# A change to a kernel

A Trainium2 kernel in Tile. Each change is traced through the code before it is run; then its result is given, and at the end why.

## The inputs

From the reference program:

~~~python
D_MODEL = 1024
BATCH = 1
SEQ = 512
DEPTH = 1
N_HEADS = 16
N_KV_HEADS = 2
GROUP = N_HEADS // N_KV_HEADS
HEAD_DIM = 64
WINDOW = 128
BLOCK = 128
ATTN_SCALE = 1.0 / math.sqrt(HEAD_DIM)
NEG_INF = -1e30
POOL_WINDOWS = (2, 4, 8, 16)
N_POOL_GROUPS = len(POOL_WINDOWS)
POOL_GROUP = 128
POOL_W = N_POOL_GROUPS * POOL_GROUP
Q_W = N_HEADS * HEAD_DIM
KV_W = N_KV_HEADS * HEAD_DIM
IN_W = Q_W + 2 * KV_W + POOL_W + 2 * D_MODEL
SPLITS = (Q_W, Q_W + KV_W, Q_W + 2 * KV_W, Q_W + 2 * KV_W + POOL_W, Q_W + 2 * KV_W + POOL_W + D_MODEL)
PEER_HEADS = 8
N_KEYS = 128
N_EXPERTS = N_KEYS * N_KEYS
D_KEY = 256
D_HALF = D_KEY // 2
PEER_TOPK = 16
PEER_CHUNK = 128
EPS = 1e-5
kernel_name = 'hybrid_swa_pool_peer_block'
_drawn_inputs = setup_inputs
def setup_inputs(seed: int = 0) -> dict:
    key = jax.random.key(seed)
    ks = jax.random.split(key, 16)
    f32 = jnp.float32
    L = DEPTH
    nrm = lambda k, shape, std: jax.random.normal(k, shape, f32) * std
    return {
        'x': jax.random.normal(ks[0], (BATCH, SEQ, D_MODEL), f32),
        'ln_mix_g': 1.0 + nrm(ks[1], (L, D_MODEL), 0.05),
        'w_in': nrm(ks[2], (L, D_MODEL, IN_W), D_MODEL ** -0.5),
        'b_in': nrm(ks[3], (L, IN_W), 0.02),
        'attn_sinks': nrm(ks[4], (L, N_HEADS), 0.5),
        'w_attn_up': nrm(ks[5], (L, Q_W, D_MODEL), Q_W ** -0.5),
        'w_pool_grp': nrm(ks[6], (L, N_POOL_GROUPS, POOL_GROUP, POOL_GROUP), POOL_GROUP ** -0.5),
        'pool_scale': 1.0 + nrm(ks[7], (L, POOL_W), 0.1),
        'w_pool_up': nrm(ks[8], (L, POOL_W, D_MODEL), POOL_W ** -0.5),
        'w_o': nrm(ks[9], (L, D_MODEL, D_MODEL), D_MODEL ** -0.5),
        'ln_ffn_g': 1.0 + nrm(ks[10], (L, D_MODEL), 0.05),
        'w_query': nrm(ks[11], (L, D_MODEL, PEER_HEADS * D_KEY), D_MODEL ** -0.5),
        'sub_keys': nrm(ks[12], (L, PEER_HEADS, 2, N_KEYS, D_HALF), D_HALF ** -0.5),
        'u_experts': nrm(ks[13], (L, N_EXPERTS, D_MODEL), D_MODEL ** -0.5),
        'v_experts': nrm(ks[14], (L, N_EXPERTS, D_MODEL), PEER_HEADS ** -0.5),
        'ln_final_g': 1.0 + nrm(ks[15], (D_MODEL,), 0.05),
    }
def setup_inputs(seed=0):
    import zlib
    import numpy as np
    out = dict(_drawn_inputs(seed))
    spreads = {}
    factors = {'b_in': 2.749, 'attn_sinks': 8.0}
    for name, (base, spread) in spreads.items():
        noise = np.random.default_rng([zlib.crc32(name.encode()), seed]).standard_normal(out[name].shape)
        drawn = base * np.exp(spread * noise) if base else spread * noise
        out[name] = __import__('jax').numpy.asarray(drawn.astype(out[name].dtype))
    for name, factor in factors.items():
        out[name] = (out[name] * factor).astype(out[name].dtype)
    return out
~~~

## The kernel

This version passes the check below. Parts that the changes do not touch are left out, as marked.

~~~python
from contextlib import ExitStack
import numpy as np
import concourse.bass as bass
import concourse.bacc as bacc
import concourse.tile as tile
from concourse import mybir
from concourse.bass_utils import run_bass_kernel_spmd
from concourse.masks import make_identity
F32 = mybir.dt.float32
F32R = mybir.dt.float32r
I32 = mybir.dt.int32
U32 = mybir.dt.uint32
AF = mybir.ActivationFunctionType
ALU = mybir.AluOpType
AX = mybir.AxisListType
P = 128
D = 1024
KD = D // P
SEQ = 512
NBLK = SEQ // P
TQ = 256
HEADS = 16
NEG = -1e30
WINDOWS = (2, 4, 8, 16)
PH = 8
TOPK = 16
NKEY = 128
SEGS = ((0, 1, 16, 0), (1, 1, 8, 16), (2, 1, 5, 24), (3, 1, 4, 29), (4, 1, 3, 33), (5, 3, 2, 36), (8, 8, 1, 42))
NCAND = 50
FEW = ((0, 1, 8, 0, 0), (1, 1, 4, 16, 8), (2, 1, 2, 24, 12), (3, 1, 2, 29, 14), (4, 1, 1, 33, 16), (5, 1, 1, 36, 17),
       (6, 1, 1, 38, 18), (7, 1, 1, 40, 19))
NFEW = 20
EPS = 1e-5
LOW = -3e38
GB = 0
LB = 1
VB = 2
NV = 2
TU = SEQ - P
NT = TU // P
TD = NV * P
TG = 16
NG = TD // TG
AJ = 4
NI = 8
R_A = 3.8
LAG = 8
T_Z, T_A, T_O, T_W, T_S = 7.0, 0.5, 2.0, 1.2, 0.0
BEHIND = 3
HP = 400
U_S = 4
LOOK = 2
KEEP = 4
HELD = (42, 50)
SC = 1.4
RAW, ROWS, WB = 3, 5, 3
class Layer:
    def __init__(self, ctx, tc, a):
        self.ctx, self.tc, self.nc, self.a = ctx, tc, tc.nc, a
        nc = self.nc
        self.c = self.pool("const", 1)
        self.s = self.pool("small", 2)
        self.w = self.pool("wstream", 2)
        self.rows = self.pool("rows", ROWS, side="right", reuse_waits="tile")
        self.work, self.owed = [], 0.0
        self.xs = ExitStack()
        self.x = self.xs.enter_context(tc.tile_pool(name="xpair", bufs=1, side="right"))
        c = self.c
        self.ident = c.tile([P, P], F32, name="ident")
        make_identity(nc, self.ident)
        self.eps = c.tile([P, 1], F32, name="eps")
        nc.vector.memset(self.eps, EPS)
        nc.scalar.activation(self.s.tile([P, 1], F32, name="sd"), self.eps, AF.Sqrt)
        self.hg = c.tile([P, D], F32, name="hg")
        self.natg = c.tile([P, D], F32, name="natg")
        self.svg = c.tile([P, 16, TOPK], F32, name="svg")
        self.sig = c.tile([P, 16, TOPK], U32, name="sig")
        self.eig = c.tile([P, P], I32, name="eig")
        self.gwg = c.tile([P, P], F32, name="gwg")
        self.hspill = nc.dram_tensor("hspill", (NBLK - 1, P, D), F32, kind="Internal").ap()
        self.ahead = nc.dram_tensor("ahead", (NKEY, P, TD), F32, kind="Internal").ap()
        self.late = nc.dram_tensor("late", (NKEY * P * P, 1), F32, kind="Internal").ap()
        self.spill = nc.dram_tensor("spill", (NG, P, NKEY, TG), F32, kind="Internal").ap()
    def consts(self):
        a = self.a
        self.pscale = self.const("pscale", a["pool_scale"], [P, 4])
        self.wgrp = self.const("wgrp", a["w_pool_grp"], [P, 4, P])
        self.icnt = self.const("icnt", a["icnt"].partition_broadcast(P), [P, 4, 16])
        self.fewpos = self.const("fewpos", a["fewpos"].partition_broadcast(P), [P, NFEW])
        self.iota = self.const("iota", a["iota"].partition_broadcast(P), [P, P])
        self.tok = self.c.tile([P, 1], I32, name="tok")
        self.nc.sync.dma_start(out=self.tok, in_=a["tok"])
    def pool(self, name, bufs, **kw):
        return self.ctx.enter_context(self.tc.tile_pool(name=name, bufs=bufs, **kw))
    def const(self, name, src, shape):
        t = self.c.tile(shape, F32, name=name)
        self.nc.sync.dma_start(out=t, in_=src)
        return t
    def split(self, src, hi, lo):
        self.nc.scalar.copy(hi, src)
        self.low(src, hi, lo)
    def mm3(self, out, l, r, first, last):
        mm = self.nc.tensor.matmul
        mm(out, lhsT=l[0], rhs=r[0], start=first, stop=False)
        mm(out, lhsT=l[0], rhs=r[1], start=False, stop=False)
        mm(out, lhsT=l[1], rhs=r[0], start=False, stop=last)
    def low(self, src, hi, lo):
        self.lowered = self.nc.vector.tensor_tensor(lo, src, hi.bitcast(F32), op=ALU.subtract).ins
    def weights(self, src, late=False):
        raw, hi, lo = (self.w.tile([P, D], t, name="w" + n, tag="w" + n, bufs=b)
                       for n, t, b in (("r", F32, RAW), ("h", F32R, WB), ("l", F32R, WB)))
        self.nc.sync.dma_start(out=raw, in_=src)
        self.nc.scalar.copy(hi, raw)
        if not late:
            self.low(raw, hi, lo)
            return hi, lo
        return (hi, lo), lambda: self.low(raw, hi, lo)
    def plan(self, keys):
        self.keys, self.ready = list(keys), []
    def fetch(self, name, i, look=LOOK):
        while self.keys and len(self.ready) <= look:
            n, j = self.keys.pop(0)
            self.ready.append(((n, j), self.weights(self.a[n][j])))
        key, w = self.ready.pop(0)
        assert key == (name, i)
        return w
    def norm(self, x, g, out):
        nc = self.nc
        ss = self.s.tile([P, 1], F32, name="ss")
        nc.scalar.activation(out, x, AF.Square, accum_out=ss)
        sd = self.s.tile([P, 1], F32, name="sd")
        nc.scalar.activation(sd, ss, AF.Sqrt, bias=self.eps, scale=1.0 / D)
        r = self.s.tile([P, 1], F32, name="r")
        nc.vector.reciprocal(r, sd)
        nc.vector.scalar_tensor_tensor(out, x, r, g, op0=ALU.mult, op1=ALU.mult)
    def transpose_split(self, x, n, hi, lo):
        nc = self.nc
        ps = self.big([P, n, P], "tr")
        for k in range(n):
            nc.tensor.transpose(ps[:, k, :], x[:, k * P:(k + 1) * P], self.ident)
        self.split(ps, hi, lo)
    def pair(self, pool, tag, nt=TU):
        return tuple(pool.tile([P, KD, nt], F32R, name=tag + n, tag=tag + n, bufs=1) for n in "hl")
    def psum(self, ctx, name, nbig):
        self.ps = ctx.enter_context(self.tc.tile_pool(name=name, bufs=1, space=bass.MemoryType.PSUM))
        self.nbig, self.nmm = nbig, 8 - 2 * nbig
    def big(self, shape, name):
        return self.ps.tile(shape, F32, name=name, tag="big", bufs=self.nbig)
    def mm_tile(self, n):
        return self.ps.tile([P, n], F32, name="mm", tag="mm", bufs=self.nmm)
    def project(self, w, x, sl, nk=KD):
        ps = self.mm_tile(sl.stop - sl.start)
        for k in range(nk):
            c = slice(k * P, (k + 1) * P)
            self.mm3(ps, (w[0][:, c], w[1][:, c]), (x[0][:, k, sl], x[1][:, k, sl]), k == 0, k == nk - 1)
        return ps
    def z_block(self, f, xn, dst):
        w = self.fetch("w_in", f)
        ps = self.mm_tile(TU)
        for k in range(KD):
            if k == KD // 2:
                yield 1
            c = slice(k * P, (k + 1) * P)
            self.mm3(ps, (w[0][:, c], w[1][:, c]), (xn[0][:, k, :], xn[1][:, k, :]), k == 0, k == KD - 1)
        self.nc.scalar.activation(dst, ps, AF.Identity, bias=self.b_in[:, f:f + 1])
    def zq(self, mp, qs, xn, f):
        if f % 2 == 0:
            qs[f // 2] = mp.tile([P, 2, TU], F32, name="q", tag="q", bufs=3)
        return self.z_block(f, xn, qs[f // 2][:, f % 2, :])
    def tick(self, amount):
        for w in self.work:
            if not w.done:
                with self.tc.issue_after(self.lowered):
                    w.spend(amount)
                return
    def lead(self, mp, t2, t4, kT, vn, carry, g, prologue, rest, others):
        nc, a = self.nc, self.a
        one = self.m.tile([P, 3, KD, P], F32, name="mh", tag="mh", bufs=1)
        two = self.m.tile([P, 24, P], F32, name="ml", tag="ml", bufs=1)
        xT, att, mT = one[:, 0], one[:, 1], one[:, 2]
        gates, qa = two[:, :16], two[:, 16:]
        yT = mp.tile([P, 4, P], F32, name="yh", tag="yh", bufs=1)
        def raw(src):
            w = self.rows.tile([P, D], F32, name="row", tag="row")
            nc.sync.dma_start(out=w, in_=src)
            return w
        def mm(ps, w, x, nk=KD):
            for k in range(nk):
                nc.tensor.matmul(ps, lhsT=w[:, k * P:(k + 1) * P], rhs=x[:, k, :], start=k == 0, stop=k == nk - 1)
        def z(f, dst, w=None):
            if w is None:
                w = raw(a["w_in"][f])
            ps = self.mm_tile(P)
            mm(ps, w, xT)
            self.copied = nc.scalar.activation(dst, ps, AF.Identity, bias=self.b_in[:, f:f + 1])
        def across(src):
            ps = self.big([P, KD, P], "tr")
            for k in range(KD):
                nc.tensor.transpose(ps[:, k, :], src[:, k * P:(k + 1) * P], self.ident)
            nc.scalar.copy(xT, ps)
        def attended(c, po):
            nc.scalar.copy(att[:, c, :], po)
        def pooled(j, y):
            nc.vector.tensor_copy(yT[:, j, :], y)
# ... lines 205 to 214 left out
        tp = self.mm_tile(P)
# ... lines 216 to 218 left out
        def step():
            for u in list(active):
                if next(u, 0) == 0:
                    active.remove(u)
# ... lines 223 to 261 left out
        ps = self.big([P, 2, 512], "ho")
# ... lines 263 to 270 left out
        subk = mp.tile([P, 16, P], F32, name="sk", tag="sk", bufs=1)
        with self.tc.issue_after(self.exp.ins):
            nc.sync.dma_start(out=subk, in_=a["sub_keys"])
        last = None
        def match(i, qT):
            if i % 4 == 0:
                self.pss = self.mm_tile(4 * P).rearrange("p (i k) -> p i k", i=4)
            nc.tensor.matmul(self.pss[:, i % 4, :], lhsT=qT, rhs=subk[:, i, :], start=True, stop=True)
            if i % 4 == 3:
                sc = t4()[:, :4 * P].rearrange("p (i k) -> p i k", i=4)
                nc.scalar.copy(sc, self.pss)
                r = range(4)
                self.top16([sc[:, j, :] for j in r], [self.svg[:, i - 3 + j, :] for j in r],
                           [self.sig[:, i - 3 + j, :] for j in r])
# ... lines 285 to 294 left out
    def mixing(self, mp, xn):
# ... lines 296 to 307 left out
        def t2():
            return mp.tile([P, TU + 16], F32, name="t2", tag="t2", bufs=7)
        def t4():
            return mp.tile([P, D], F32, name="t4", tag="t4", bufs=4)
        def prologue(j):
            b = j
            if j < NT:
                rows = slice(b * P, (b + 1) * P)
                self.norm(xin[:, b, :], g, nat[:, b, :])
                self.transpose_split(nat[:, b, :], KD, xn[0][:, :, rows], xn[1][:, :, rows])
        def attended(tq):
            return lambda c, po: self.split(po, att[0][:, c, tq], att[1][:, c, tq])
        def pooled(j, y):
            self.split(y, yp[0][:, j, :], yp[1][:, j, :])
        qs = {}
        g = t4()
        self.mask = mp.tile([P, 2 * P], F32, name="mask", bufs=1)
        kT = mp.tile([P, 2, SEQ], F32, name="kT", bufs=1)
        vn = mp.tile([P, NBLK, P], F32, name="vn", bufs=1)
        carry = mp.tile([P, 4, 16], F32, name="carry", bufs=1)
        xin = mp.tile([P, NT, D], F32, name="xin", tag="al")
        nat = mp.tile([P, NT, D], F32, name="xnat", tag="ah")
        nc.sync.dma_start(out=self.hg, in_=a["x"][0, :P, :])
        nc.scalar.dma_start(out=g, in_=a["ln_mix_g"][0].partition_broadcast(P))
        def rest():
            self.b_in = self.const("b_in", a["b_in"], [P, 30])
            self.sinks = self.const("sinks", a["attn_sinks"][0].partition_broadcast(P), [P, HEADS])
            nc.sync.dma_start(out=self.mask, in_=a["mask"])
        def others():
            self.consts()
            for b in range(NT):
                nc.sync.dma_start(out=xin[:, b, :], in_=a["x"][0, (b + 1) * P:(b + 2) * P, :])
        self.lead(mp, t2, t4, kT, vn, carry, g, prologue, rest, others)
        def room():
            t = mp.tile([P, 2048], F32, name="sk", tag="sk", bufs=1)
            at = 0
            def take(n, shape, dt=F32):
                nonlocal at
                size = int(np.prod(shape[1:]))
                v = t[:, at:at + size]
                at += size
                if dt != F32:
                    v = v.bitcast(dt)
                if len(shape) == 3:
                    v = v.rearrange("p (a b) -> p a b", a=shape[1])
                return v
            return take
        def eq(shape):
            v = t4()[:, :int(np.prod(shape[1:]))]
            return v.rearrange("p (a b c) -> p a b c", a=shape[1], b=shape[2])
        self.work = [Background(self.select(room(), eq, self.svg, self.sig, self.eig, self.gwg)),
                     Background(self.gather(self.natg, self.eig, self.gwg))]
        def run(*steps):
            for s in steps:
                for _ in s:
                    pass
# ... lines 364 to 373 left out
        tp = self.mm_tile(TU)
# ... lines 375 to 380 left out
        yp = tuple(mp.tile([P, 4, TU], F32R, name="y" + n, tag="y" + n, bufs=1) for n in "hl")
        gates = {}
        def gate(f):
            gates[f] = t2()[:, :TU]
            return self.z_block(f, xn, gates[f])
        run(self.zq(mp, qs, xn, 1))
        self.tick(T_Z)
        last, pools = None, []
        for n, (kind, f) in enumerate(attend):
# ... lines 390 to 442 left out
    def attention(self, t4, b, quad, q, tq, kT, vn, put):
# ... lines 444 to 453 left out
        def t(n):
            return self.s.tile([P, 2, 2], F32, name=n)
# ... lines 456 to 510 left out
        ps = self.mm_tile(n)
        nc.tensor.matmul(ps, lhsT=self.wgrp[:, g, :], rhs=pl, start=True, stop=True)
        y = t2()[:, :n]
        nc.scalar.activation(y, ps, AF.Copy, scale=self.pscale[:, g:g + 1])
        put(g, y)
    def residual(self, wp, mg, xn2):
        nc = self.nc
        nat = {}
        g = wp.tile([P, D], F32, name="gf")
        nc.scalar.dma_start(out=g, in_=self.a["ln_ffn_g"][0].partition_broadcast(P))
        wo = {0: self.fetch("w_o", 0)}
        def load(k):
            raw = self.w.tile([P, D], F32, name="wr", tag="wr", bufs=RAW)
            nc.sync.dma_start(out=raw, in_=self.a["w_o"][k])
            wo[k] = [wp.tile([P, D], F32R, name=f"wo{z}{k}") for z in "hl"]
            self.split(raw, *wo[k])
        def project(blocks):
            ps = [self.big([P, 2, 512], "ho") for _ in blocks]
            for k in range(KD):
                if k not in wo:
                    load(k)
                self.tick(T_W)
                for j, b in enumerate(blocks):
                    sl = slice((b - 1) * P, b * P)
                    for n in range(2):
                        c = slice(n * 512, (n + 1) * 512)
                        self.mm3(ps[j][:, n, :], (mg[0][:, k, sl], mg[1][:, k, sl]),
                                 (wo[k][0][:, c], wo[k][1][:, c]), k == 0, k == KD - 1)
            for j, b in enumerate(blocks):
                hb = wp.tile([P, D], F32, name="hb", tag="hb", bufs=2)
                nc.sync.dma_start(out=hb, in_=self.a["x"][0, b * P:(b + 1) * P, :])
                nc.vector.tensor_tensor(hb, ps[j].rearrange("p a b -> p (a b)"), hb, op=ALU.add)
                nc.sync.dma_start(out=self.hspill[b - LB], in_=hb)
                nat[b] = wp.tile([P, D], F32, name="nat", tag="nat", bufs=2)
                self.norm(hb, g, nat[b])
        def spread(blocks):
            for b in blocks:
                rows = slice((b - 1) * P, b * P)
                self.transpose_split(nat[b], KD, xn2[0][:, :, rows], xn2[1][:, :, rows])
# ... lines 550 to 552 left out
    def scores(self, xn2, tp, sv, si, subk):
# ... lines 554 to 556 left out
        for i in range(2):
            w = self.weights(self.a["w_query"][i])
            lead[i] = w, self.project(w, xn2, slice(0, TQ))
        def match(i, qT):
            n = i - i % 4
            if i == n:
                pss[n] = [self.big([P, 2, 4, P], "pss") for _ in range(2)]
            for b in range(NT):
                nc.tensor.matmul(pss[n][b // 2][:, b % 2, i - n, :], lhsT=qT[:, b * P:(b + 1) * P], rhs=subk[:, i, :],
                                 start=True, stop=True)
            if i < n + 3:
                return
            for j in range(NT):
                b = LB + j
                sc = tp.tile([P, 4, P], F32, name="sc", tag="sc", bufs=2)
                nc.scalar.copy(sc, pss[n][j // 2][:, j % 2])
                self.top16([sc[:, i, :] for i in r], [sv[b][:, n + i, :] for i in r], [si[b][:, n + i, :] for i in r])
        last = None
        for i in range(16):
            qT = tp.tile([P, TU], F32, name="qT", tag="qT", bufs=2)
            if i in lead:
                w, ps = lead[i]
                nc.scalar.copy(qT[:, :TQ], ps)
                nc.scalar.copy(qT[:, TQ:], self.project(w, xn2, slice(TQ, TU)))
            else:
                nc.scalar.copy(qT, self.project(self.weights(self.a["w_query"][i]), xn2, slice(0, TU)))
            if i:
                match(i - 1, last)
            last = qT
            yield
        match(i, last)
    def top16(self, src, vals, idx):
        v = self.nc.vector
        for s, x in zip(src, vals):
            v.max(x[:, :8], s)
        for s, x, i in zip(src, vals, idx):
            v.max_index(i[:, :8], x[:, :8], s)
        for s, x in zip(src, vals):
            v.match_replace(s, x[:, :8], s, LOW)
        for s, x in zip(src, vals):
            v.max(x[:, 8:], s)
        for s, x, i in zip(src, vals, idx):
            v.max_index(i[:, 8:], x[:, 8:], s)
    def select(self, t, wide, sv, si, ei, g):
        nc = self.nc
        v = nc.vector
        sf = t("sf", [P, 16, TOPK])
        v.tensor_copy(sf, si)
        svp = sv.rearrange("p (h t) k -> p h t k", t=2)
        sfp = sf.rearrange("p (h t) k -> p h t k", t=2)
        v.tensor_scalar(sfp[:, :, 0, :], sfp[:, :, 0, :], float(NKEY), None, op0=ALU.mult)
        cv, ce = t("cv", [P, PH, NCAND]), t("ce", [P, PH, NCAND])
        for src, dst in ((svp, cv), (sfp, ce)):
            for a0, na, n, off in SEGS:
                v.tensor_tensor(dst[:, :, off:off + na * n].rearrange("p h (a b) -> p h a b", a=na),
                                src[:, :, 0, a0:a0 + na].unsqueeze(3).to_broadcast([P, PH, na, n]),
                                src[:, :, 1, :n].unsqueeze(2).to_broadcast([P, PH, na, n]), op=ALU.add)
        fv, fi = t("fv", [P, PH, TOPK]), t("fi", [P, PH, TOPK], U32)
        yield 5 * SC
        for n in range(0, PH, 4):
            r = range(n, n + 4)
            self.top16([cv[:, i, :] for i in r], [fv[:, i, :] for i in r], [fi[:, i, :] for i in r])
            yield 3 * SC
        ff, ef = t("ff", [P, PH, TOPK]), t("ef", [P, PH, TOPK])
        v.tensor_copy(ff, fi)
        g = g.rearrange("p (h k) -> p h k", h=PH)
        v.tensor_tensor(g, fv, fv[:, :, 0:1].to_broadcast([P, PH, TOPK]), op=ALU.subtract)
        few = t("few", [P, PH, NFEW])
        for a0, na, n, off, at in FEW:
            v.tensor_copy(few[:, :, at:at + na * n], ce[:, :, off:off + na * n])
        for k0, k1, nh, pos, cand in ((0, 8, 4, self.fewpos, few), (8, 16, 2, self.iota[:, :NCAND], ce)):
            nk, w = k1 - k0, cand.shape[2]
            for h in range(0, PH, nh):
                if k0 == 8 and h == 0:
                    nc.scalar.activation(g, g, AF.Exp)
                hs, shape = slice(h, h + nh), [P, nh, nk, w]
                eq = wide(shape)
                v.tensor_tensor(eq, pos.unsqueeze(1).unsqueeze(1).to_broadcast(shape),
                                ff[:, hs, k0:k1].unsqueeze(3).to_broadcast(shape), op=ALU.is_equal)
                v.tensor_tensor(eq, eq, cand[:, hs, :].unsqueeze(2).to_broadcast(shape), op=ALU.mult)
                v.reduce_sum(ef[:, hs, k0:k1], eq, axis=AX.X)
                yield (2.2 if k0 == 0 else 2.8) * SC
        v.tensor_copy(ei, ef.rearrange("p h k -> p (h k)"))
        den = t("gden", [P, PH])
        v.reduce_sum(den, g, axis=AX.X)
        v.reciprocal(den, den)
        v.tensor_tensor(g, g, den.unsqueeze(2).to_broadcast([P, PH, TOPK]), op=ALU.mult)
        yield SC
    def indices(self, tp, ei):
        v = self.nc.vector
        ij = tp.tile([P, 2, P], I32, name="ij", tag="ij", bufs=1)
        v.tensor_scalar(ij[:, 0, :], ei, 7, None, op0=ALU.arith_shift_right)
        v.tensor_scalar(ij[:, 1, :], ei, NKEY - 1, None, op0=ALU.bitwise_and)
        jf = tp.tile([P, 2, P], F32, name="jf", tag="jf", bufs=2)
        v.tensor_copy(jf[:, 0, :], ij[:, 0, :])
        v.tensor_scalar(jf[:, 1, :], ij[:, 1, :], -1.0, None, op0=ALU.mult)
        return jf
    def onehot(self, tp, c, jf, g):
        nc = self.nc
        v = nc.vector
        ps = self.mm_tile(3 * P)
        for n, src in enumerate((jf[:, 0, :], jf[:, 1, :], g)):
            nc.tensor.transpose(ps[:, n * P:(n + 1) * P], src, self.ident)
        yield 2
        tr = tp.tile([P, 4, P], F32, name="tr3", tag="tr3", bufs=1)
        v.tensor_copy(tr[:, :3, :].rearrange("p a b -> p (a b)"), ps)
        v.tensor_scalar(tr[:, 3, :], ps[:, 2 * P:], -1.0, None, op0=ALU.mult)
        iob = self.iota.unsqueeze(1).to_broadcast([P, 8, P])
        gs = {}
        def absolute(n):
            u = 8 * n
            ohj = tp.tile([P, 8, P], F32, name="ohj", tag="k4", bufs=4)
            for z in range(8):
                nc.scalar.activation(ohj[:, z, :], self.iota, AF.Abs, bias=tr[:, 1, u + z:u + z + 1])
            return ohj
        def build(n, ohj):
            u = 8 * n
            for z in range(8):
                nc.scalar.activation(ohj[:, z, :], ohj[:, z, :], AF.Relu, bias=tr[:, 2, u + z:u + z + 1],
                                     scale=tr[:, 3, u + z:u + z + 1])
            ohi = tp.tile([P, 8, P], F32, name="ohi", tag="k4", bufs=4)
            v.tensor_tensor(ohi, iob, tr[:, 0, u:u + 8].unsqueeze(2).to_broadcast([P, 8, P]), op=ALU.is_equal)
            return ohj, ohi
        def product(n, ohj, ohi):
            t0 = 8 * n % TG
            if t0 == 0:
                gs[0] = tp.tile([P, NKEY, TG], F32, name="gs", tag="gs", bufs=2)
            pg = self.big([P, 8, P], "pg")
            for z in range(8):
                nc.tensor.matmul(pg[:, z, :], lhsT=ohj[:, z, :], rhs=ohi[:, z, :], start=True, stop=True)
            nc.scalar.copy(gs[0][:, :, t0:t0 + 8].rearrange("p i t -> p t i"), pg)
            if t0 + 8 == TG:
                nc.sync.dma_start(out=self.spill[(c * P + 8 * n) // TG], in_=gs[0])
        last = None
        for n in range(P // 8):
            ohj = absolute(n)
            yield 2.4
            new = build(n, ohj)
            yield 3.2
            if last:
                product(n - 1, *last)
                yield 1.9
            last = new
        product(n, *last)
    def u_part(self, n, w, xn2):
        nc = self.nc
        ps = self.project(w, xn2, slice(0, TU))
        if n % AJ == 0:
            self.a1 = self.ga.tile([P, AJ, P], F32, name="a1", bufs=2)
        nc.scalar.activation(self.a1[:, n % AJ, :], ps[:, :P], AF.Gelu)
        if n % AJ == AJ - 1:
            nc.sync.dma_start(out=self.late.rearrange("(n j t) o -> n j (t o)", j=P, t=P)[n - AJ + 1:n + 1]
                              .rearrange("n j t -> j n t"), in_=self.a1)
        if self.room:
            self.room -= 1
            ga = self.held[n] = self.home.tile([P, TD], F32, name=f"gk{n}", bufs=1)
        else:
            ga = self.ga.tile([P, TD], F32, name="ga", tag="ga", bufs=4)
        nc.scalar.activation(ga, ps[:, P:], AF.Gelu)
        if n not in self.held:
            nc.sync.dma_start(out=self.ahead[n], in_=ga)
    def reload(self, n):
        if n in self.held:
            return self.held.pop(n)
        ga = self.ga.tile([P, TD], F32, name="gar", tag="gar", bufs=3)
        self.nc.sync.dma_start(out=ga, in_=self.ahead[n])
        return ga
    def gate_tile(self, n, q, parts=4):
        b = n // NI
        if q == 0:
            self.gts[b] = self.dp.tile([P, NG, NI, TG], F32, name="gt", tag="gt", bufs=2)
        s = slice(q * NG // parts, (q + 1) * NG // parts)
        self.nc.sync.dma_start(out=self.gts[b][:, s].rearrange("p g i t -> p g (i t)"),
                               in_=self.spill[s, :, n:n + NI, :].rearrange("g p i t -> p g (i t)"))
    def v_mm(self, n, w, v, acc):
        for c in range(NV):
            sl = slice(c * P, (c + 1) * P)
            for i in range(2):
                cl = slice(i * 512, (i + 1) * 512)
                self.mm3(acc[c][:, i, :], (w[0][:, sl], w[1][:, sl]), (v[0][:, cl], v[1][:, cl]),
                         n == 0, n == NKEY - 1)
    def mix(self, m):
        nc, dp, gts = self.nc, self.dp, self.gts
        ga = self.reload(m)
        if 0 < m % NI < 5 and m - m % NI + NI < NKEY:
            self.gate_tile(m - m % NI + NI, m % NI - 1)
        wf, wh, wl = (dp.tile([P, TD], t, name="w" + k, tag="wf" + k)
                      for k, t in (("f", F32), ("h", F32R), ("l", F32R)))
        yield
        nc.vector.tensor_tensor(wf.rearrange("p (g t) -> p g t", t=TG), ga.rearrange("p (g t) -> p g t", t=TG),
                                gts[m // NI][:, :, m % NI, :], op=ALU.mult)
        nc.scalar.copy(wh, wf)
        self.ws[m] = (wh, wl)
        yield
        self.low(wf, wh, wl)
    def v_load(self, m):
        self.vs[m], low = self.weights(self.a["v_experts"][m * P:(m + 1) * P, :], late=True)
        return low
    def open_dense(self):
        self.ws, self.vs, self.gts = {}, {}, {}
        v_low = self.v_load(0)
        for q in range(4):
            self.gate_tile(0, q)
        step = self.mix(0)
        next(step)
        def finish():
            v_low()
            for _ in step:
                pass
        return finish
    def dense(self, acc, fetch):
        rate = PH * TOPK / (NKEY - 3 - LAG)
        for n in range(NKEY):
            m = n + 1
            if m < NKEY:
                step = self.mix(m)
                next(step)
                next(step)
                v_low = self.v_load(m)
                if m >= LAG:
                    fetch.spend(rate)
                next(step, None)
                v_low()
            self.v_mm(n, self.ws.pop(n), self.vs.pop(n), acc)
    def rows_of(self, tab, ei, s):
        t = self.rows.tile([P, D], F32, name="row", tag="row")
        self.nc.gpsimd.indirect_dma_start(out=t, out_offset=None, in_=tab,
                                          in_offset=bass.IndirectOffsetOnAxis(ap=ei[:, s:s + 1], axis=0))
        return t
    def gather_late(self, ei, ea, g, z):
        nc = self.nc
        act = self.dp.tile([P, PH * TOPK], F32, name="act1", bufs=1)
        def elem(s):
            nc.gpsimd.indirect_dma_start(out=act[:, s:s + 1], out_offset=None, in_=self.late,
                                         in_offset=bass.IndirectOffsetOnAxis(ap=ea[:, s:s + 1], axis=0))
        for k in range(TOPK):
            elem(k)
        yield 1
        for h in range(PH):
            hs = slice(h * TOPK, (h + 1) * TOPK)
            nc.vector.tensor_tensor(act[:, hs], act[:, hs], g[:, hs], op=ALU.mult)
            for s in range(h * TOPK, (h + 1) * TOPK):
                if h + 1 < PH:
                    elem(s + TOPK)
                v = self.rows_of(self.a["v_experts"], ei, s)
                nc.vector.scalar_tensor_tensor(z, v, act[:, s:s + 1], z, op0=ALU.mult, op1=ALU.add)
                yield 1
    def gather(self, xn, ei, g):
        nc, a = self.nc, self.a
        act = self.s.tile([P, PH * TOPK], F32, name="act")
        z = self.hg
        lag = TOPK + BEHIND
        def dot(s):
            u = self.rows_of(a["u_experts"], ei, s)
            nc.vector.scalar_tensor_tensor(u, u, 1.0, xn, op0=ALU.mult, op1=ALU.mult, accum_out=act[:, s:s + 1])
        def add(s):
            v = self.rows_of(a["v_experts"], ei, s)
            nc.vector.scalar_tensor_tensor(z, v, act[:, s:s + 1], z, op0=ALU.mult, op1=ALU.add)
# ... lines 815 to 825 left out
    def final(self, b, y, g, acc=None):
        nc = self.nc
        t = self.rows.tile([P, D], F32, name="fin", tag="row")
        ss = self.s.tile([P, 2], F32, name="ssf")
        sd, r = (self.s.tile([P, 1], F32, name=n) for n in ("sdf", "rf"))
        halves = [slice(i * 512, (i + 1) * 512) for i in range(2)]
        for i, c in enumerate(halves):
            if acc is not None:
                nc.vector.tensor_tensor(y[:, c], acc[:, i, :], y[:, c], op=ALU.add)
            nc.scalar.activation(t[:, c], y[:, c], AF.Square, accum_out=ss[:, i:i + 1])
        nc.vector.tensor_tensor(ss[:, :1], ss[:, :1], ss[:, 1:], op=ALU.add)
        nc.scalar.activation(sd, ss[:, :1], AF.Sqrt, bias=self.eps, scale=1.0 / D)
        nc.vector.reciprocal(r, sd)
        for c in halves:
            nc.vector.scalar_tensor_tensor(t[:, c], y[:, c], r, g[:, c], op0=ALU.mult, op1=ALU.mult)
            nc.sync.dma_start(out=self.a["out"][0, b * P:(b + 1) * P, c], in_=t[:, c])
    def run(self):
        nc, tc, a = self.nc, self.tc, self.a
        xn2 = self.pair(self.x, "x")
        with tc.tile_pool(name="merged", bufs=1) as self.m:
            with ExitStack() as ps, tc.tile_pool(name="mixing", bufs=1) as mp:
# ... lines 847 to 849 left out
            with tc.tile_pool(name="wo", bufs=1, reuse_waits="tile") as wp:
                self.residual(wp, mg, xn2)
        fetch = self.work[-1]
        self.ga = self.pool("ga", 2, reuse_waits="tile")
        self.held, self.home, self.room = {}, self.ga, KEEP
        with tc.tile_pool(name="route", bufs=1, side="right", reuse_waits="tile") as tp:
            def pool(b):
                return self.ga if b == LB else tp
            def small(n, shape, dt=F32):
                return tp.tile(shape, dt, name=n, tag=n, bufs=1)
            def wide(shape):
                return tp.tile(shape, F32, name="eq", tag="k4", bufs=4)
            late_blocks = range(LB, NBLK)
            sv = {b: tp.tile([P, 16, TOPK], F32, name=f"sv{b}") for b in late_blocks}
            si = {b: tp.tile([P, 16, TOPK], U32, name=f"si{b}") for b in late_blocks}
            ei = {b: pool(b).tile([P, P], I32, name=f"ei{b}", bufs=1) for b in late_blocks}
            gw = {b: pool(b).tile([P, P], F32, name=f"gw{b}", bufs=1) for b in late_blocks}
            ea = self.ga.tile([P, P], I32, name="ea", bufs=1)
            jf = {}
            def choose(b):
                yield from self.select(small, wide, sv[b], si[b], ei[b], gw[b])
                if b >= VB:
                    jf[b] = self.indices(tp, ei[b])
                else:
                    nc.vector.tensor_scalar(ea, ei[b], 7, None, op0=ALU.logical_shift_left)
                    nc.vector.tensor_tensor(ea, ea, self.tok.to_broadcast([P, P]), op=ALU.bitwise_or)
                yield 1
            def spread(b):
                yield from self.onehot(tp, b - VB, jf[b], gw[b])
            ahead = 0
            def part():
                nonlocal ahead
                with tc.high_priority(HP):
                    w = self.weights(a["u_blocks"][ahead])
                    after = self.lowered
                self.u_part(ahead, w, xn2)
                ahead += 1
                return after
            with tc.tile_pool(name="score", bufs=1, side="right", reuse_waits="tile") as sp:
                subk = sp.tile([P, 16, P], F32, name="subk")
                nc.scalar.dma_start(out=subk, in_=a["sub_keys"])
                for i, _ in enumerate(self.scores(xn2, sp, sv, si, subk)):
                    if i % U_S == U_S - 1:
                        part()
                    self.tick(T_S)
            self.home, self.room = self.pool("held", 1, reuse_waits="tile"), HELD[0]
            bg = Background(choose(2), choose(3), spread(2), choose(LB), spread(3))
            rate = (2 * PH * TOPK - fetch.spent) / (NKEY - ahead - 4)
            while not bg.done:
                after = part()
                with tc.issue_after(after):
                    bg.spend(R_A)
                    fetch.spend(rate)
        self.home, self.room = self.pool("more", 1, reuse_waits="tile"), HELD[1]
        while ahead < NKEY:
            with tc.issue_after(part()):
                fetch.spend(rate)
        fetch.spend(1e9)
        self.xs.close()
        with tc.tile_pool(name="dense", bufs=2, reuse_waits="tile") as self.dp:
            dp = self.dp
            acc = [self.big([P, 2, 512], "acc") for _ in range(NV)]
            gf = dp.tile([P, D], F32, name="gfin", bufs=1)
            nc.sync.dma_start(out=gf, in_=a["ln_final_g"].partition_broadcast(P))
            h1 = dp.tile([P, D], F32, name="h1", bufs=1)
            nc.sync.dma_start(out=h1, in_=self.hspill[0])
            mix = self.open_dense()
            late = Background(self.gather_late(ei[LB], ea, gw[LB], h1))
            late.spend(0.01)
            mix()
            self.final(GB, self.hg, gf)
            with tc.manual_schedule(engines={mybir.EngineType.PE, mybir.EngineType.DVE, mybir.EngineType.Activation, mybir.EngineType.Pool}):
                self.dense(acc, late)
            late.spend(1e9)
            self.final(LB, h1, gf)
            for c in range(NV):
                hb = self.w.tile([P, D], F32, name="hb", tag="wr", bufs=RAW)
                nc.sync.dma_start(out=hb, in_=self.hspill[VB - LB + c])
                self.final(VB + c, hb, gf, acc[c])
class Background:
    def __init__(self, *steps):
        self.queue, self.credit, self.spent = list(steps), 0.0, 0.0
    def add(self, steps):
        self.queue.append(steps)
    @property
    def done(self):
        return not self.queue
    def spend(self, amount):
        self.credit += amount
        while self.credit > 0 and self.queue:
            cost = next(self.queue[0], None)
            if cost is None:
                self.queue.pop(0)
            else:
                self.credit -= cost
                self.spent += cost
def blocks(w):
    k, n = w.shape[0] // P, w.shape[1] // P
    return w.reshape(k, P, n, P).transpose(2, 1, 0, 3).reshape(n, P, k * P)
def kernel(**inputs):
    x = {k: np.asarray(v) for k, v in inputs.items()}
    f = np.float32
    q, c = np.arange(P)[:, None], np.arange(2 * P)[None, :]
    rel = q + P - c
    t = np.arange(16)
    arrays = {
        "x": x["x"],
# ... lines 957 to 969 left out
        "u_experts": x["u_experts"][0],
        "u_blocks": x["u_experts"][0].reshape(NKEY, P, KD, P).transpose(0, 3, 2, 1).reshape(NKEY, P, D),
        "v_experts": x["v_experts"][0],
        "mask": np.where((rel >= 0) & (rel < P), 0.0, NEG).astype(f),
        "icnt": np.array([[1.0 / min(i + 1, w) for i in t] for w in WINDOWS], f),
        "iota": np.arange(P, dtype=f),
        "tok": np.arange(P, dtype=np.int32)[:, None],
        "fewpos": np.concatenate([np.arange(off, off + na * n) for _, na, n, off, _ in FEW]).astype(f),
    }
    arrays = {k: np.ascontiguousarray(v) for k, v in arrays.items()}
    nc = bacc.Bacc("TRN2", target_bir_lowering=False, num_devices=1)
    a = {k: nc.dram_tensor(k, v.shape, mybir.dt.from_np(v.dtype), kind="ExternalInput").ap() for k, v in arrays.items()}
    a["out"] = nc.dram_tensor("out", (1, SEQ, D), F32, kind="ExternalOutput").ap()
# ... lines 983 to 987 left out
~~~

## The check

Each version is built for the chip and then run in the instruction-level simulator with its race detector on. The run must end, and the outputs must be finite and agree with the reference within bounds. A version can fail by a data race, a semaphore race, a deadlock, NaN or inf, wrong values, a read of memory that it has not written, or a refusal by the build. The simulator fills memory that was never written with NaN and refuses most reads of bytes that still belong to an earlier tile. Tile gives a tile its slot at its first write; tiles of one tag take their slots in the order in which the code first writes them, while other ready work may be reordered; a deadlock over slots is found when the kernel is built. The race detector takes semaphore waits and drains, with what follows from them, as order. Queue order serves between TensorE's matmuls and transposes, except in the row-tile case below; on another engine it does not order a compute instruction's write after an earlier compute instruction's read, whatever the distance. It also counts as data races, when nothing orders them, two engines on one PSUM bank and 32-partition quadrant, reads included; two matmuls from different row tiles of one tiling mode into one bank and quadrant; and two Pool instructions in which different Q7 cores both read or both write the same 16 partitions, the cores being counted from each operand's start partition. A wait on an engine's compute instruction covers its earlier compute instructions. Most reads of SBUF or PSUM bytes last written under another tensor's name are refused, padding included.

## Change 1, to the kernel above

~~~diff
--- before.py
+++ after.py
@@ -4,6 +4,7 @@
 import concourse.bacc as bacc
 import concourse.tile as tile
 from concourse import mybir
+from concourse.bass_types import dram_disjoint_views
 from concourse.bass_utils import run_bass_kernel_spmd
 from concourse.masks import make_identity
 F32 = mybir.dt.float32
@@ -39,19 +40,19 @@
 TU = SEQ - P
 NT = TU // P
 TD = NV * P
-TG = 16
-NG = TD // TG
+NZ = 16
 AJ = 4
-NI = 8
+NI = 4
 R_A = 3.8
 LAG = 8
 T_Z, T_A, T_O, T_W, T_S = 7.0, 0.5, 2.0, 1.2, 0.0
 BEHIND = 3
 HP = 400
+R_S = 1.5
 U_S = 4
 LOOK = 2
 KEEP = 4
-HELD = (42, 50)
+HELD = (64, 60)
 SC = 1.4
 RAW, ROWS, WB = 3, 5, 3
 class Layer:
@@ -80,7 +81,8 @@
         self.hspill = nc.dram_tensor("hspill", (NBLK - 1, P, D), F32, kind="Internal").ap()
         self.ahead = nc.dram_tensor("ahead", (NKEY, P, TD), F32, kind="Internal").ap()
         self.late = nc.dram_tensor("late", (NKEY * P * P, 1), F32, kind="Internal").ap()
-        self.spill = nc.dram_tensor("spill", (NG, P, NKEY, TG), F32, kind="Internal").ap()
+        self.gate = nc.dram_tensor("gate", (NKEY * P * TD, 1), F32, kind="Internal").ap()
+        self.parts = dram_disjoint_views(self.gate, NV * TOPK)
     def consts(self):
         a = self.a
         self.pscale = self.const("pscale", a["pool_scale"], [P, 4])
@@ -88,7 +90,7 @@
         self.icnt = self.const("icnt", a["icnt"].partition_broadcast(P), [P, 4, 16])
         self.fewpos = self.const("fewpos", a["fewpos"].partition_broadcast(P), [P, NFEW])
         self.iota = self.const("iota", a["iota"].partition_broadcast(P), [P, P])
-        self.tok = self.c.tile([P, 1], I32, name="tok")
+        self.tok = self.c.tile([P, NV], I32, name="tok")
         self.nc.sync.dma_start(out=self.tok, in_=a["tok"])
     def pool(self, name, bufs, **kw):
         return self.ctx.enter_context(self.tc.tile_pool(name=name, bufs=bufs, **kw))
@@ -584,6 +586,11 @@
                 match(i - 1, last)
             last = qT
             yield
+            if i == 0:
+                zero = tp.tile([P, D * 2], F32, name="zero", bufs=1)
+                nc.vector.memset(zero, 0.0)
+                blank = self.gate.rearrange("(a p f) o -> a p (f o)", p=P, f=D * 2)
+            nc.sync.dma_start(out=blank[i], in_=zero)
         match(i, last)
     def top16(self, src, vals, idx):
         v = self.nc.vector
@@ -642,62 +649,22 @@
         v.reciprocal(den, den)
         v.tensor_tensor(g, g, den.unsqueeze(2).to_broadcast([P, PH, TOPK]), op=ALU.mult)
         yield SC
-    def indices(self, tp, ei):
-        v = self.nc.vector
-        ij = tp.tile([P, 2, P], I32, name="ij", tag="ij", bufs=1)
-        v.tensor_scalar(ij[:, 0, :], ei, 7, None, op0=ALU.arith_shift_right)
-        v.tensor_scalar(ij[:, 1, :], ei, NKEY - 1, None, op0=ALU.bitwise_and)
-        jf = tp.tile([P, 2, P], F32, name="jf", tag="jf", bufs=2)
-        v.tensor_copy(jf[:, 0, :], ij[:, 0, :])
-        v.tensor_scalar(jf[:, 1, :], ij[:, 1, :], -1.0, None, op0=ALU.mult)
-        return jf
-    def onehot(self, tp, c, jf, g):
-        nc = self.nc
-        v = nc.vector
-        ps = self.mm_tile(3 * P)
-        for n, src in enumerate((jf[:, 0, :], jf[:, 1, :], g)):
-            nc.tensor.transpose(ps[:, n * P:(n + 1) * P], src, self.ident)
-        yield 2
-        tr = tp.tile([P, 4, P], F32, name="tr3", tag="tr3", bufs=1)
-        v.tensor_copy(tr[:, :3, :].rearrange("p a b -> p (a b)"), ps)
-        v.tensor_scalar(tr[:, 3, :], ps[:, 2 * P:], -1.0, None, op0=ALU.mult)
-        iob = self.iota.unsqueeze(1).to_broadcast([P, 8, P])
-        gs = {}
-        def absolute(n):
-            u = 8 * n
-            ohj = tp.tile([P, 8, P], F32, name="ohj", tag="k4", bufs=4)
-            for z in range(8):
-                nc.scalar.activation(ohj[:, z, :], self.iota, AF.Abs, bias=tr[:, 1, u + z:u + z + 1])
-            return ohj
-        def build(n, ohj):
-            u = 8 * n
-            for z in range(8):
-                nc.scalar.activation(ohj[:, z, :], ohj[:, z, :], AF.Relu, bias=tr[:, 2, u + z:u + z + 1],
-                                     scale=tr[:, 3, u + z:u + z + 1])
-            ohi = tp.tile([P, 8, P], F32, name="ohi", tag="k4", bufs=4)
-            v.tensor_tensor(ohi, iob, tr[:, 0, u:u + 8].unsqueeze(2).to_broadcast([P, 8, P]), op=ALU.is_equal)
-            return ohj, ohi
-        def product(n, ohj, ohi):
-            t0 = 8 * n % TG
-            if t0 == 0:
-                gs[0] = tp.tile([P, NKEY, TG], F32, name="gs", tag="gs", bufs=2)
-            pg = self.big([P, 8, P], "pg")
-            for z in range(8):
-                nc.tensor.matmul(pg[:, z, :], lhsT=ohj[:, z, :], rhs=ohi[:, z, :], start=True, stop=True)
-            nc.scalar.copy(gs[0][:, :, t0:t0 + 8].rearrange("p i t -> p t i"), pg)
-            if t0 + 8 == TG:
-                nc.sync.dma_start(out=self.spill[(c * P + 8 * n) // TG], in_=gs[0])
-        last = None
-        for n in range(P // 8):
-            ohj = absolute(n)
-            yield 2.4
-            new = build(n, ohj)
-            yield 3.2
-            if last:
-                product(n - 1, *last)
-                yield 1.9
-            last = new
-        product(n, *last)
+    def scatter(self, c, ea, g):
+        sync, order = (mybir.DependencyInfo(k, mybir.DependencyReason.DATA)
+                       for k in (mybir.DependencyClass.Sync, mybir.DependencyClass.NoSync))
+        last = []
+        for h in range(PH):
+            now = []
+            for k in range(TOPK):
+                s = h * TOPK + k
+                ins = self.nc.gpsimd.indirect_dma_start(
+                    out=self.parts[c * TOPK + k], out_offset=bass.IndirectOffsetOnAxis(ap=ea[:, s:s + 1], axis=0),
+                    in_=g[:, s:s + 1], in_offset=None, compute_op=ALU.add).ins
+                for p in now[:1] if now else last:
+                    self.tc.add_manual_dep(ins, p.name, order if now else sync, reason="one head after the other")
+                now.append(ins)
+                yield 1
+            last = now
     def u_part(self, n, w, xn2):
         nc = self.nc
         ps = self.project(w, xn2, slice(0, TU))
@@ -724,10 +691,10 @@
     def gate_tile(self, n, q, parts=4):
         b = n // NI
         if q == 0:
-            self.gts[b] = self.dp.tile([P, NG, NI, TG], F32, name="gt", tag="gt", bufs=2)
-        s = slice(q * NG // parts, (q + 1) * NG // parts)
-        self.nc.sync.dma_start(out=self.gts[b][:, s].rearrange("p g i t -> p g (i t)"),
-                               in_=self.spill[s, :, n:n + NI, :].rearrange("g p i t -> p g (i t)"))
+            self.gts[b] = self.dp.tile([P, NI, TD], F32, name="gt", tag="gt", bufs=2)
+        s = slice(q * NI // parts, (q + 1) * NI // parts)
+        self.nc.sync.dma_start(out=self.gts[b][:, s],
+                               in_=self.gate.rearrange("(n p t) o -> p n (t o)", p=P, t=TD)[:, n + s.start:n + s.stop])
     def v_mm(self, n, w, v, acc):
         for c in range(NV):
             sl = slice(c * P, (c + 1) * P)
@@ -743,8 +710,7 @@
         wf, wh, wl = (dp.tile([P, TD], t, name="w" + k, tag="wf" + k)
                       for k, t in (("f", F32), ("h", F32R), ("l", F32R)))
         yield
-        nc.vector.tensor_tensor(wf.rearrange("p (g t) -> p g t", t=TG), ga.rearrange("p (g t) -> p g t", t=TG),
-                                gts[m // NI][:, :, m % NI, :], op=ALU.mult)
+        nc.vector.tensor_tensor(wf, ga, gts[m // NI][:, m % NI], op=ALU.mult)
         nc.scalar.copy(wh, wf)
         self.ws[m] = (wh, wl)
         yield
@@ -853,29 +819,24 @@
         self.ga = self.pool("ga", 2, reuse_waits="tile")
         self.held, self.home, self.room = {}, self.ga, KEEP
         with tc.tile_pool(name="route", bufs=1, side="right", reuse_waits="tile") as tp:
-            def pool(b):
-                return self.ga if b == LB else tp
             def small(n, shape, dt=F32):
                 return tp.tile(shape, dt, name=n, tag=n, bufs=1)
             def wide(shape):
-                return tp.tile(shape, F32, name="eq", tag="k4", bufs=4)
+                return tp.tile(shape, F32, name="eq", tag="k4", bufs=3)
             late_blocks = range(LB, NBLK)
             sv = {b: tp.tile([P, 16, TOPK], F32, name=f"sv{b}") for b in late_blocks}
             si = {b: tp.tile([P, 16, TOPK], U32, name=f"si{b}") for b in late_blocks}
-            ei = {b: pool(b).tile([P, P], I32, name=f"ei{b}", bufs=1) for b in late_blocks}
-            gw = {b: pool(b).tile([P, P], F32, name=f"gw{b}", bufs=1) for b in late_blocks}
-            ea = self.ga.tile([P, P], I32, name="ea", bufs=1)
-            jf = {}
+            ei, gw, ea = ({b: self.ga.tile([P, P], t, name=f"{n}{b}", bufs=1) for b in late_blocks}
+                          for n, t in (("ei", I32), ("gw", F32), ("ea", I32)))
+            spread = Turns()
             def choose(b):
                 yield from self.select(small, wide, sv[b], si[b], ei[b], gw[b])
+                c = max(b - VB, 0)
+                nc.vector.tensor_scalar(ea[b], ei[b], 7 if b == LB else 8, None, op0=ALU.logical_shift_left)
+                nc.vector.tensor_tensor(ea[b], ea[b], self.tok[:, c:c + 1].to_broadcast([P, P]), op=ALU.bitwise_or)
                 if b >= VB:
-                    jf[b] = self.indices(tp, ei[b])
-                else:
-                    nc.vector.tensor_scalar(ea, ei[b], 7, None, op0=ALU.logical_shift_left)
-                    nc.vector.tensor_tensor(ea, ea, self.tok.to_broadcast([P, P]), op=ALU.bitwise_or)
+                    spread.queue.append(self.scatter(c, ea[b], gw[b]))
                 yield 1
-            def spread(b):
-                yield from self.onehot(tp, b - VB, jf[b], gw[b])
             ahead = 0
             def part():
                 nonlocal ahead
@@ -893,17 +854,21 @@
                         part()
                     self.tick(T_S)
             self.home, self.room = self.pool("held", 1, reuse_waits="tile"), HELD[0]
-            bg = Background(choose(2), choose(3), spread(2), choose(LB), spread(3))
+            bg = Background(choose(2), choose(3), choose(LB))
             rate = (2 * PH * TOPK - fetch.spent) / (NKEY - ahead - 4)
             while not bg.done:
                 after = part()
                 with tc.issue_after(after):
                     bg.spend(R_A)
                     fetch.spend(rate)
+                    spread.spend(R_S)
         self.home, self.room = self.pool("more", 1, reuse_waits="tile"), HELD[1]
+        late = (NV * PH * TOPK - spread.spent) / (NKEY - ahead - 4)
         while ahead < NKEY:
             with tc.issue_after(part()):
                 fetch.spend(rate)
+                spread.spend(late)
+        spread.spend(1e9)
         fetch.spend(1e9)
         self.xs.close()
         with tc.tile_pool(name="dense", bufs=2, reuse_waits="tile") as self.dp:
@@ -914,7 +879,7 @@
             h1 = dp.tile([P, D], F32, name="h1", bufs=1)
             nc.sync.dma_start(out=h1, in_=self.hspill[0])
             mix = self.open_dense()
-            late = Background(self.gather_late(ei[LB], ea, gw[LB], h1))
+            late = Background(self.gather_late(ei[LB], ea[LB], gw[LB], h1))
             late.spend(0.01)
             mix()
             self.final(GB, self.hg, gf)
@@ -943,6 +908,20 @@
             else:
                 self.credit -= cost
                 self.spent += cost
+class Turns(Background):
+    def spend(self, amount):
+        self.credit = min(self.credit + amount, 1e9)
+        while self.credit > 0 and self.queue:
+            cost = next(self.queue[0], None)
+            if cost is None:
+                self.queue.pop(0)
+                continue
+            self.credit -= cost
+            self.spent += cost
+            if self.spent % TOPK == 0:
+                self.queue.append(self.queue.pop(0))
+        if not self.queue:
+            self.credit = min(self.credit, 0)
 def blocks(w):
     k, n = w.shape[0] // P, w.shape[1] // P
     return w.reshape(k, P, n, P).transpose(2, 1, 0, 3).reshape(n, P, k * P)
@@ -973,7 +952,7 @@
         "mask": np.where((rel >= 0) & (rel < P), 0.0, NEG).astype(f),
         "icnt": np.array([[1.0 / min(i + 1, w) for i in t] for w in WINDOWS], f),
         "iota": np.arange(P, dtype=f),
-        "tok": np.arange(P, dtype=np.int32)[:, None],
+        "tok": np.arange(P, dtype=np.int32)[:, None] + P * np.arange(NV, dtype=np.int32)[None, :],
         "fewpos": np.concatenate([np.arange(off, off + na * n) for _, na, n, off, _ in FEW]).astype(f),
     }
     arrays = {k: np.ascontiguousarray(v) for k, v in arrays.items()}
~~~

### Trace

1. The hunks in order.
 - Import of `dram_disjoint_views`.
 - `TG`, `NG` removed; `NZ = 16` added; `NI` 8 to 4; `R_S = 1.5`; `HELD` (42, 50) to (64, 60).
 - DRAM `spill` replaced by `gate`, (NKEY*P*TD, 1), with `self.parts`, 32 views of it.
 - `tok` becomes [P, 2], in the tile and in the host array.
 - `scores`: a `zero` tile [P, 2048] and one DMA into `blank[i]` per trip.
 - `indices` and `onehot` removed; `scatter` added (Pool indirect DMA, accumulate add).
 - `gate_tile` and `mix` take the new layout.
 - `run`: `k4` goes from 4 to 3 buffers; `ei`, `gw`, `ea` for three blocks sit in `ga`; `Turns` queue `spread`; a `late` rate.
 - The `Turns` class.

2. Removed names. `TG` and `NG` stood in `spill`, `onehot`, `gate_tile` and `mix`, all replaced. `jf`, `indices`, `pool(b)` and `self.spill` have no printed user left. `self.big(..., "pg")` goes with `onehot`; its tag "big" still serves scores and acc. The waits removed include those between the `gs` copy, its store and the `gate_tile` load; the `gate` tensor must supply the last one again.

3. Gate layout. Index = expert*256 + token, token in 0..255. An expert is n*128+p, so the flat index is (n*128+p)*256+t, and `gate.rearrange("(n p t) o -> p n (t o)", p=128, t=256)` gives [p, n, t]. `ea = ei << 8`, then OR with `tok[:, c]` = p + 128c: at p=127, c=1 that is 255, below 256, so OR equals addition. The largest index is 16383*256+255 = 4194303, the last element. For LB: shift 7, tok[:, 0] = p, as before. `c = max(b - VB, 0)` gives 0 for LB=1, 0 for block 2, 1 for block 3. The token column order of `ga` is `ps[:, P:]`: block 2 then block 3. It matches.

4. Does `mix` read the right slice? `gts[m//4][:, m%4]` is [P, 256], `ga` is [P, 256], `wf` is [P, 256]. The partition of `ga` is the expert within u_block n (`u_blocks` puts column j as expert n*128+j), and the `gate` partition p is the same j. This closes.

5. `gate_tile` with NI=4, parts=4: q=0 gives slice 0..1, q=3 gives 3..4, so one n each. In `mix` the refill condition is `0 < m % NI < 5`: m%4 in 1, 2, 3, so q = 0, 1, 2 only. Is q=3 ever loaded? With NI=8, m%8 took 1..4, q=0..3. With NI=4, m%4 never reaches 4, and the diff leaves that line unaltered. Run by hand:
 - `open_dense`: `gate_tile(0, q)` for q=0..3 loads gts[0] fully; mix(0) has m%4 = 0.
 - m=1: gate_tile(4, 0) makes gts[1] and loads n=4.
 - m=2: gate_tile(4, 1) loads n=5.
 - m=3: gate_tile(4, 2) loads n=6.
 - m=4: 0 < 0 is false. Nothing is loaded.
 - m=5: gate_tile(8, 0) makes gts[2].
 - m=7: reads `gts[1][:, 3]`, which no line wrote in this tile.
 The printed `parts=4` default and the call `self.gate_tile(m - m % NI + NI, m % NI - 1)` leave no other writer.

6. Could the fourth slice be covered otherwise? The slice is `q * NI // parts` to `(q+1) * NI // parts` = q to q+1. With q=2 it is 2..3. The out tile is `[:, s]`, so index 3 stays unwritten. `gts` is set only in `open_dense` and `gate_tile`; `mix` is wholly printed in the passing text, and the diff's hunk begins just after the condition, at `wf, wh, wl`. The hunk header `@@ -743,8 +710,7 @@` shows no change above it. The finding: at m=7 VectorE reads 256 floats per partition of `gt` that were never written by that tile.

7. How would that read appear? `gt` has bufs=2: gts[0] takes slot 0, gts[1] slot 1, both first tiles of the tag in the `dense` pool. The bytes of slot 1 at index 3 hold either untouched memory or what another pool's tile (`xpair`, `route` or others closed earlier) left there. The simulator refuses a read of bytes last written under another tensor's name, and never-written bytes are NaN. Where another tile left them, it is refused as a stale read. The range lies where large earlier pools stood (route, score and xpair were released on the right side, mixing and merged on the left), so a stale owner is likely.

8. Scatter ordering, checked briefly. Within one DMA the indices ea[:, s] carry distinct tokens p, so no destination repeats. Within one head the 16 k's are distinct experts for the same token, so their destinations differ. Across heads the same expert and token may repeat: the first instruction of the next head takes a Sync dependence on all 16 of `last`; the others take a NoSync edge to `now[0]` on the same Pool queue, so they issue after its wait. The Trainium skill states that an accumulate must wait for the earlier DMA's semaphore, and the wait here covers all 16. Blocks 2 and 3 use different tokens, hence different elements, and separate views `parts[c*16+k]`, at most 31.

9. Zeroing before scatter. `blank = gate.rearrange("(a p f) o -> a p (f o)", p=128, f=2048)`: 4194304/(128*2048) = 16 rows, a = 0..15. The code after `yield` runs on resumption of trips i=0..15; `enumerate(self.scores(...))` drains the generator, so all 16 run. `zero` is made at i=0, before its first use. The scatter writes through `parts`, whose dependence on writes to `self.gate` rests on the builder helper, which is not printed.

10. `Turns`. `spent` counts 1 per yield; at each multiple of 16 the head of the queue goes to the back, so heads of the two blocks alternate. If `next` returns None the generator is popped. In `spread.spend(1e9)` the total is 256 steps, and the queue empties. `choose` for block 3 writes other `ea`, `gw` tiles than block 2. Nothing hangs here.

11. Space. `zero` adds 8 KiB to `score`, HELD moves to 64 and 60 KiB of tiles, while `gs` (2 × 8 KiB) and one `k4` go. `room` at 4 + 64 + 60 = 128 can hold every n. The surrounding pool totals cannot be formed from the printed lines, as the left-out parts enter.

12. Weighing. One fault is certain on every schedule: gts[1][:, 3] at m=7, and so for every later block of four, since the fourth quarter of each is never loaded. A refusal for space or a race over the `gate` views stays possible but unsupported. The likeliest end is a refused read of memory that the tile never wrote.

Verdict before the run: it reads memory that it has not written, or goes out of bounds (chance of passing: 4 in 100).

### Result

The version read memory that it had not written, or went out of bounds.

~~~text
RuntimeError: Attempt to read data for sbuf tensor gt_11501 (id: 1434) accessed memory that's potentially conflicting with
  - xl_86 (line 145, 
~~~

## Trying a fix

Steps 5 and 6 found this fault. The reader `gt_11501` is a tile of `gate_tile`; `xl_86` is the low half of `self.pair(self.x, "x")`, whose bytes the unwritten quarter still shows. The message is cut after "line 145, ". `mix` must load all four slices in three calls.

~~~diff
--- before.py
+++ after.py
@@ -707,5 +707,5 @@
         ga = self.reload(m)
         if 0 < m % NI < 5 and m - m % NI + NI < NKEY:
-            self.gate_tile(m - m % NI + NI, m % NI - 1)
+            self.gate_tile(m - m % NI + NI, m % NI - 1, NI - 1)
         wf, wh, wl = (dp.tile([P, TD], t, name="w" + k, tag="wf" + k)
                       for k, t in (("f", F32), ("h", F32R), ("l", F32R)))
~~~

With three parts the slices are 0..1, 1..2 and 2..4, so the calls at m%4 = 1, 2, 3 fill the tile before the next block reads it. `open_dense` keeps its four calls with four parts. The tile size and slot count stay the same, and each new tile begins after the last multiply on the tile two blocks back. The remaining risk lies in faults the refusal hid: order between `blank`, the scatter views and the loads, or wrong values. Chance of passing: 85 in 100.

The patched version passed the check.

The run confirms that the fourth quarter was the missing data. The patched version was not run on a chip. The patch cures the fault: the third call fetches slices 2 and 3, and every load stays. It gives up only the separate load of the last slice, now tied to slice 2. The cause's "must load all four slices in three calls" is too strong: a fourth call at `m % NI == 0`, with `q` equal to the residue, also serves.

## Why change 1 failed

A prefetch split over the trips of a block must request every part before that part's first read, so the guard, the part index and the number of parts have to fit the period `NI`. Before the change, eight residues left room for all four parts, since 1 to 4 gave `q` 0 to 3. A chip would be harmed too: by the code the multiply would take stale bytes as gates for the last expert block of each group of four after the first group.

The trace in hindsight. Step 5 decided it, and step 6 closed the other writers of index 3. Step 7 left open stale owner or untouched memory; the result settles it for the stale owner, in `xpair`, which the step had named. Step 11 is false in one clause: "`room` at 4 + 64 + 60 = 128 can hold every n". Its sizes are right, since `HELD` counts tiles and each `gk` is [P, 256] F32, 1 KiB per partition. But `self.room` is assigned, not added to: the three `choose` generators cost 118.92 in all, so at `R_A = 3.8` the loop over `bg` calls `part` 32 times, and the other 32 of `HELD[0]` are lost. So 4 + 32 + 60 = 96 tiles are held, and the other 32 still go through `self.ahead`; the failure does not rest on this. Step 9 rested on the unprinted `dram_disjoint_views`; the patched version's pass answers it for the simulator.

To carry over. When a block-size constant changes, run every modulus guard and prefetch index that uses it over one full period, and check that each part of the next buffer is still requested before its first read.
